# A change to a kernel

A Trainium2 kernel in Tile. Each change is traced through the code before it is run; then its result is given, and at the end why.

## The inputs

From the reference program:

~~~python
D_MODEL = 1024
BATCH = 1
SEQ = 2048
DEPTH = 1
DEC_BATCH = 8
DEC_SEQ = 4
PAST_LEN = 8192
PAGE_SIZE = 128
HG_HEADS = 4
HG_DK = 128
HG_DV = 128
HG_FWIDTH = HG_HEADS * HG_DK
HG_WIDTH = HG_HEADS * HG_DV
HG_CHUNK = 64
N_Q = 8
N_KV = 2
HEAD_DIM = 64
GROUP = N_Q // N_KV
WINDOW = 128
ROT_DIM = HEAD_DIM // 4
ROPE_THETA = 500000.0
SWA_WIDTH = N_Q * HEAD_DIM
D_FF = 4 * D_MODEL
EPS = 1e-6
NEG_INF = -1e30
IN_SPLITS = (HG_FWIDTH, HG_FWIDTH, HG_WIDTH, HG_WIDTH, SWA_WIDTH, N_KV * HEAD_DIM, N_KV * HEAD_DIM, D_MODEL, D_MODEL)
D_IN = sum(IN_SPLITS)
kernel_name = "hgrn2_swa_sink_gated_hybrid_step"
_drawn_inputs = setup_inputs
def setup_inputs(seed: int = 0) -> dict:
    key = jax.random.key(seed)
    ks = jax.random.split(key, 18)
    f32 = jnp.float32
    wb = min(WINDOW, PAST_LEN)
    nrm = lambda k, s, sc: jax.random.normal(k, s, f32) * sc
    return {
        "x_prompt": nrm(ks[0], (BATCH, SEQ, D_MODEL), 1.0),
        "x_sample": nrm(ks[1], (DEC_BATCH, DEC_SEQ, D_MODEL), 1.0),
        "cache_swa_k": nrm(ks[2], (DEPTH, DEC_BATCH, wb, N_KV, HEAD_DIM), 1.0),
        "cache_swa_v": nrm(ks[3], (DEPTH, DEC_BATCH, wb, N_KV, HEAD_DIM), 1.0),
        "state_hgrn": nrm(ks[4], (DEPTH, DEC_BATCH, HG_HEADS, HG_DK, HG_DV), 0.3),
        "w_in": nrm(ks[5], (DEPTH, D_MODEL, D_IN), D_MODEL ** -0.5),
        "hgrn_lb_logits": nrm(ks[6], (DEPTH + 1, HG_FWIDTH), 0.5),
        "hgrn_norm_w": 1.0 + nrm(ks[7], (DEPTH, HG_HEADS, HG_DV), 0.02),
        "sinks": nrm(ks[8], (DEPTH, N_Q), 1.0),
        "w_up_a": nrm(ks[9], (DEPTH, HG_WIDTH, D_MODEL), HG_WIDTH ** -0.5),
        "w_up_b": nrm(ks[10], (DEPTH, SWA_WIDTH, D_MODEL), SWA_WIDTH ** -0.5),
        "w_o": nrm(ks[11], (DEPTH, D_MODEL, D_MODEL), D_MODEL ** -0.5),
        "norm1_w": 1.0 + nrm(ks[12], (DEPTH, D_MODEL), 0.02),
        "norm2_w": 1.0 + nrm(ks[13], (DEPTH, D_MODEL), 0.02),
        "w_ff1": nrm(ks[14], (DEPTH, D_MODEL, D_FF), D_MODEL ** -0.5),
        "w_ff2": nrm(ks[15], (DEPTH, D_FF, D_MODEL), D_FF ** -0.5),
        "normf_w": 1.0 + nrm(ks[16], (D_MODEL,), 0.02),
    }
def setup_inputs(seed=0):
    import zlib
    import numpy as np
    out = dict(_drawn_inputs(seed))
    spreads = {}
    factors = {'hgrn_norm_w': 21.727,
     'sinks': 200.0,
     'norm2_w': 8.612,
     'normf_w': 23.457,
     'w_up_b': 5.098}
    for name, (base, spread) in spreads.items():
        noise = np.random.default_rng([zlib.crc32(name.encode()), seed]).standard_normal(out[name].shape)
        drawn = base * np.exp(spread * noise) if base else spread * noise
        out[name] = __import__('jax').numpy.asarray(drawn.astype(out[name].dtype))
    for name, factor in factors.items():
        out[name] = (out[name] * factor).astype(out[name].dtype)
    return out
~~~

## The kernel

This version passes the check below. Parts that the changes do not touch are left out, as marked.

~~~python
from contextlib import ExitStack
import concourse.bass as bass
import concourse.tile as tile
from concourse import mybir
from concourse._compat import with_exitstack
F32 = mybir.dt.float32
F32R = mybir.dt.float32r
BF16 = mybir.dt.bfloat16
U8 = mybir.dt.uint8
AF = mybir.ActivationFunctionType
ALU = mybir.AluOpType
AX = mybir.AxisListType
PSUM = bass.MemoryType.PSUM
P = 128
D = 1024
KD = D // P
HH = 4
NQ = 8
NKV = 2
HD = 64
G = NQ // NKV
SW = NQ * HD
W = 128
DFF = 4 * D
EPS = 1e-6
NEG = -1e30
DB = 8
DS = 4
NS = DB * DS
BT = 512
GC = 256
C_HQ, C_HF, C_HI, C_HG, C_SQ, C_GA, C_GB = 0, 512, 1024, 1536, 2048, 2816, 3840
LEVELS = (1, 2, 4, 8, 16, 32, 64)
def F(ap):
    return ap.bitcast(F32)
# ... lines 36 to 42 left out
):
    nc = tc.nc
    SEQ = x_p.shape[1]
    xp, xs = x_p[0], x_s.rearrange("b q d -> (b q) d")
    yp, ys = y_p[0], y_s.rearrange("b q d -> (b q) d")
    w_in, w_ua, w_ub, w_o, w1, w2 = w_in[0], w_ua[0], w_ub[0], w_o[0], w1[0], w2[0]
    bt = min(BT, SEQ)
    nblk = SEQ // bt
    ncb = bt // P
    TM = bt + NS
    NTM = ncb + 1
    cp = ctx.enter_context(tc.tile_pool(name="cp", bufs=1))
    big = ctx.enter_context(tc.tile_pool(name="big", bufs=1))
    wp = ctx.enter_context(tc.tile_pool(name="wp", bufs=1))
    wk = ctx.enter_context(tc.tile_pool(name="wk", bufs=1))
    pp = ctx.enter_context(tc.tile_pool(name="pp", bufs=1, space=PSUM))
    def psum(tag, bufs, name):
        return pp.tile([P, 512], F32, tag=tag, bufs=bufs, name=name)
    def mm_ps(name):
        return psum("mm", 3, name)
    def tp_ps(name):
        return psum("tp", 2, name)
    def hg_ps(name):
        return psum("hg", 2, name)
    def sw_ps(name):
        return psum("sw", 1, name)
    def t4(name, dt=F32):
        return wk.tile([P, 1024], dt, tag="t4", bufs=3, name=name)
    def t2(name):
        return wk.tile([P, 512], F32, tag="t2", bufs=3, name=name)
    def small(name, n, bufs=4):
        return wk.tile([P, n], F32, tag=f"s{n}", bufs=bufs, name=name)
    cf = cp.tile([P, c_f32.shape[1]], F32, name="cf")
# ... lines 76 to 82 left out
    cu = cp.tile([P, c_msk.shape[1]], U8, name="cu")
# ... lines 84 to 89 left out
    rot = cp.tile([P, SEQ // P + 1, 32], F32, name="rot")
    nc.gpsimd.dma_start(rot, c_rot.rearrange("p (c r) -> p c r", r=32))
    neg = cp.tile([P, 1], F32, name="neg")
    nc.gpsimd.memset(neg, NEG)
    rows = wk.tile([P, P], F32, tag="t4", bufs=3, name="rows")
# ... lines 95 to 100 left out
    cols = cp.tile([P, 28], F32, name="cols")
    nc.scalar.copy(cols, rp[:, 0:28])
    n1c, n2c, l0, l1 = cols[:, 0:8], cols[:, 8:16], cols[:, 16:20], cols[:, 20:24]
    lbw = cp.tile([P, 6, HH], F32, name="lbw")
# ... lines 105 to 114 left out
    hn5 = cp.tile([P, HH], F32, name="hn5")
    nc.vector.tensor_scalar(hn5, cols[:, 24:28], 0.5, None, ALU.mult)
    snk = cp.tile([P, NQ], F32, name="snk")
    nc.gpsimd.dma_start(snk, sinks[0].partition_broadcast(P))
    st = cp.tile([P, HH, P], F32, name="state")
    v_last = cp.tile([P, P], F32, name="v_last")
    def unit(parts, a, name):
        raw = wp.tile([P, 1024], F32, tag="raw", bufs=3, name="r_" + name)
        raw3 = raw.rearrange("p (a b) -> p a b", a=a)
        for (p0, p1, src) in parts:
            nc.sync.dma_start(raw3[p0:p1], src)
        wh = wp.tile([P, 1024], F32R, tag="wh", bufs=4, name="h_" + name)
        wl = wp.tile([P, 1024], F32R, tag="wl", bufs=4, name="l_" + name)
        nc.scalar.copy(wh, raw)
        nc.vector.tensor_tensor(wl, raw, F(wh), ALU.subtract)
        return wh.rearrange("p (a b) -> p a b", a=a), wl.rearrange("p (a b) -> p a b", a=a)
    def unit_rows(w, k0, a, c0, nc_, name):
        src = w[k0 * P:(k0 + a) * P, c0:c0 + nc_].rearrange("(k p) c -> p k c", p=P)
        return unit([(0, P, src)], a, name)
    def gemm_T(ps, n, wts, acts, t0):
        nk = len(wts)
        for k in range(nk):
            wh, wl = wts[k]
            xh, xl = acts[k]
            rh = xh[:, t0:t0 + n]
            rl = xl[:, t0:t0 + n]
            nc.tensor.matmul(ps[:, 0:n], wh, rh, start=(k == 0), stop=False)
            nc.tensor.matmul(ps[:, 0:n], wh, rl, start=False, stop=False)
            nc.tensor.matmul(ps[:, 0:n], wl, rh, start=False, stop=(k == nk - 1))
    def gemm_N(ps, n, wts, acts, r0, nr):
        nk = len(wts)
        for k in range(nk):
            wh, wl = wts[k]
            xh, xl = acts[k]
            lh = xh[:, r0:r0 + nr]
            ll = xl[:, r0:r0 + nr]
            nc.tensor.matmul(ps[0:nr, 0:n], lh, wh, start=(k == 0), stop=False)
            nc.tensor.matmul(ps[0:nr, 0:n], lh, wl, start=False, stop=False)
            nc.tensor.matmul(ps[0:nr, 0:n], ll, wh, start=False, stop=(k == nk - 1))
    def rstd_of(dst, ssq, n):
        nc.gpsimd.tensor_scalar(dst, ssq, 1.0 / n, EPS, ALU.mult, ALU.add)
        w = dst.shape[1]
        nc.gpsimd.tensor_tensor(dst, dst, negh[0:dst.shape[0]].broadcast_to([dst.shape[0], w]), ALU.pow)
    def sum_sq(dst, src, n):
        junk = wk.tile([P, 1024], BF16, tag="junk", bufs=1, name="junk")
        nc.scalar.activation(junk[0:src.shape[0], 0:n], src, AF.Square, accum_out=dst)
    def norm_to_T(src, hsrc, nr, r0, dstH, dstL, wcol, name):
        ssq = small("ss_" + name, 1)
        sum_sq(ssq[0:nr], src[0:nr, :], D)
        rs = small("rs_" + name, 1)
        rstd_of(rs[0:nr], ssq[0:nr], D)
        nc.vector.tensor_scalar(hsrc[0:nr, :], src[0:nr, :], rs[0:nr, 0:1], None, ALU.mult)
        for half in range(2):
            tp = tp_ps(f"tp_{name}_{half}")
            for kk in range(4):
                k = half * 4 + kk
                nc.tensor.transpose(tp[:, kk * P:kk * P + nr], hsrc[0:nr, k * P:(k + 1) * P], ident[0:nr, 0:nr])
            for kk in range(4):
                k = half * 4 + kk
                o = dstH[:, k, r0:r0 + nr]
                nc.scalar.activation(o, tp[:, kk * P:kk * P + nr], AF.Copy, scale=wcol[:, k:k + 1])
                nc.vector.scalar_tensor_tensor(dstL[:, k, r0:r0 + nr], tp[:, kk * P:kk * P + nr], wcol[:, k:k + 1], F(o), ALU.mult, ALU.subtract)
    def split_out(dh, dl, src):
        nc.scalar.copy(dh, src)
        nc.vector.tensor_tensor(dl, src, F(dh), ALU.subtract)
    kt_prev = None
    for bi in range(nblk):
        smp = bi == nblk - 1
        ns = NS if smp else 0
        T = bt + ns
        pt0 = bi * bt
        B = f"b{bi}"
        if not smp:
            segs = [(0, T)]
        elif T > 512:
            segs = [(0, ns + 256), (ns + 256, 256)]
        else:
            segs = [(0, T)]
        tiles = ([("s", 0, NS, -1)] if smp else []) + [("p", ns + c * P, P, c) for c in range(ncb)]
        def pieces(s0_, n):
            out = []
            if smp and s0_ < NS:
                out.append(("s", 0, NS, 0))
                if n > NS:
                    out.append(("p", NS, n - NS, s0_ + NS - NS))
            else:
                out.append(("p", 0, n, s0_ - ns))
            return out
        pa = bi % 2
        def tA(par, dt, name):
            return big.tile([P, 16 * TM], dt, tag=f"A{par}", name=name)
        def tB(dt, name):
            return big.tile([P, max(4 * TM + 512 * ncb, 8 * TM)], dt, tag="B", bufs=2, name=name)
        def tC(dt, name):
            return big.tile([P, 1024 * NTM], dt, tag="C", name=name)
        hT_t = tA(pa, F32R, "hT_" + B)
        hT = hT_t[:, 0:16 * T].rearrange("p (s k t) -> p s k t", s=2, k=KD)
        hTH, hTL = hT[:, 0], hT[:, 1]
        for (kind, r0, nr, c) in tiles:
            xt = t4(f"x_{B}_{c}")
            src = xs if kind == "s" else xp[pt0 + c * P:pt0 + (c + 1) * P, :]
            nc.sync.dma_start(xt[0:nr, :], src)
            norm_to_T(xt, xt, nr, r0, hTH, hTL, n1c, f"a{B}{c}")
        h_acts = [(hTH[:, k, :], hTL[:, k, :]) for k in range(KD)]
        Wt = tA(1 - pa, F32, "W_" + B)
        n4 = 4 * bt
        qW = Wt[:, 0:n4].rearrange("p (h t) -> p h t", h=HH)
        kW = Wt[:, n4:2 * n4].rearrange("p (h t) -> p h t", h=HH)
        fW = Wt[:, 2 * n4:3 * n4].rearrange("p (h t) -> p h t", h=HH)
        aW = Wt[:, 3 * n4:4 * n4].rearrange("p (h t) -> p h t", h=HH)
        sW = Wt[:, 4 * n4:4 * n4 + 16 * NS].rearrange("p (x h t) -> p x h t", x=4, h=HH)
        qS, kS, fS, aS = (sW[:, i] for i in range(4))
        SV = tB(F32, "SV_" + B)
        qT = SV[:, 0:4 * T].rearrange("p (g t) -> p g t", g=G)
        vN = SV[:, 4 * TM:4 * TM + 512 * ncb].rearrange("p (c e) -> p c e", e=512)
        if smp:
            vS = wk.tile([NS, 512], F32, tag="vS", name="vS")
        def colT(c0, h, name, fn):
            wh, wl = unit_rows(w_in, 0, KD, c0 + h * P, P, name)
            for (t0, n) in segs:
                ps = mm_ps(f"ps_{name}_{t0}")
                gemm_T(ps, n, [(wh[:, k, :], wl[:, k, :]) for k in range(KD)], h_acts, t0)
                for (kind, o, ln, d0) in pieces(t0, n):
                    fn(ps[:, o:o + ln], kind, d0, ln, h)
        def ev_f(ps, kind, d0, ln, h):
            fx, kx = (fS, kS) if kind == "s" else (fW, kW)
            fo, ko = fx[:, h, d0:d0 + ln], kx[:, h, d0:d0 + ln]
            nc.scalar.activation(fo, ps, AF.Tanh, scale=0.5)
            nc.vector.tensor_scalar(fo, fo, f_b[:, h:h + 1], f_a[:, h:h + 1], ALU.mult, ALU.add)
            nc.vector.tensor_scalar(ko, fo, -1.0, 1.0, ALU.mult, ALU.add)
        def ev_q(ps, kind, d0, ln, h):
            qx = qS if kind == "s" else qW
            nc.scalar.copy(qx[:, h, d0:d0 + ln], ps)
        def ev_g(ps, kind, d0, ln, h):
            gx = fS if kind == "s" else fW
            go = gx[:, h, d0:d0 + ln]
            tg = t2(f"tg_{B}_{h}_{d0}_{kind}")
            nc.scalar.activation(tg[:, 0:ln], ps, AF.Tanh, scale=0.5)
            nc.scalar.activation(go, ps, AF.Copy, scale=hn5[:, h:h + 1])
            nc.vector.scalar_tensor_tensor(go, tg[:, 0:ln], 1.0, go, ALU.add, ALU.mult)
        for h in range(HH):
            colT(C_HQ, h, f"hq{B}{h}", ev_q)
        for h in range(HH):
            colT(C_HF, h, f"hf{B}{h}", ev_f)
        def colN(c0, name, fn):
            us = [unit_rows(w_in, 4 * i, 4, c0, 256, f"{name}{i}") for i in range(2)]
            wts = [(us[k // 4][0][:, k % 4, :], us[k // 4][1][:, k % 4, :]) for k in range(KD)]
            for (kind, r0, nr, c) in tiles:
                ps = mm_ps(f"ps_{name}_{c}")
                gemm_N(ps, 256, wts, h_acts, r0, nr)
                fn(ps[0:nr, 0:256], kind, c, nr)
        for gq in range(2):
            def ev_v(ps, kind, c, nr, gq=gq):
                o = vS[:, gq * 256:(gq + 1) * 256] if kind == "s" else vN[:, c, gq * 256:(gq + 1) * 256]
                nc.scalar.copy(o, ps)
            colN(C_HI + gq * 256, f"hi{B}{gq}", ev_v)
        def hgrn_levels(q, k, f, at, levels, nt, L, name):
            nch = max(nt // L, 1)
            ni = HH * nch
            def chv(x, h, c):
                return x[:, h, c * L:(c + 1) * L]
            dgs = []
            per = 512 // L
            for i0 in range(0, ni, per):
                dg = hg_ps(f"dg_{name}_{i0}")
                for i in range(i0, min(i0 + per, ni)):
                    h, c = divmod(i, nch)
                    nc.tensor.matmul(dg[0:L, (i - i0) * L:(i - i0 + 1) * L], chv(k, h, c), chv(q, h, c), start=True, stop=True)
                dgs.append(dg)
            for j, dg in enumerate(dgs):
                cnt = min(per, ni - j * per)
                nh = cnt // nch
                nc.vector.tensor_tensor(
                    at[0:L, j * nh:(j + 1) * nh, :].rearrange("p h (c t) -> p h c t", t=L),
                    dg[0:L, 0:cnt * L].rearrange("p (h c t) -> p h c t", h=nh, t=L),
                    ident[0:L, 0:L].unsqueeze(1).unsqueeze(1).broadcast_to([L, nh, nch, L]), ALU.mult)
            nc.vector.tensor_tensor(q, q, f, ALU.mult)
            gcur = f
            for li, m in enumerate(levels):
                a = nt // (2 * m)
                q5 = q.rearrange("p h (a two m) -> p h a two m", two=2, m=m)
                k5 = k.rearrange("p h (a two m) -> p h a two m", two=2, m=m)
                g4 = gcur.rearrange("p h (a two) -> p h a two", two=2)
                lv = hg_ps(f"lv_{name}_{m}")
                hl = L // 2
                for i in range(ni):
                    h, c = divmod(i, nch)
                    ac = L // (2 * m)
                    nc.tensor.matmul(
                        lv[0:L, i * hl:(i + 1) * hl].rearrange("p (a m) -> p a m", m=m),
                        chv(k, h, c), q5[:, h, c * ac:(c + 1) * ac, 1, :], start=True, stop=True)
                gl = g4[:, :, :, 0].unsqueeze(3).broadcast_to([P, HH, a, m])
                gr = g4[:, :, :, 1].unsqueeze(3).broadcast_to([P, HH, a, m])
                nc.vector.tensor_tensor(q5[:, :, :, 1, :], q5[:, :, :, 1, :], gl, ALU.mult)
                nc.vector.tensor_tensor(k5[:, :, :, 0, :], k5[:, :, :, 0, :], gr, ALU.mult)
                gn = wk.tile([P, HH, a], F32, tag=f"g{a}", bufs=1, name=f"g_{name}_{m}")
                nc.vector.tensor_tensor(gn, g4[:, :, :, 0], g4[:, :, :, 1], ALU.mult)
                gcur = gn
                lm = lmask[0:L, li * 64:li * 64 + hl].rearrange("p (a m) -> p a m", m=m)
                for c in range(nch):
                    nc.vector.copy_predicated(
                        chv(at, slice(None), c)[0:L].rearrange("p h (a two m) -> p h a two m", two=2, m=m)[:, :, :, 1, :],
                        lm.unsqueeze(1).broadcast_to([L, HH, L // (2 * m), m]),
                        lv[0:L, 0:ni * hl].rearrange("p (h c a m) -> p h c a m", c=nch, h=HH, m=m)[:, :, c])
            return gcur
        hres = []
        gc = min(GC, bt)
        for gi in range(bt // gc):
            sl = slice(gi * gc, (gi + 1) * gc)
            hres.append(hgrn_levels(qW[:, :, sl], kW[:, :, sl], fW[:, :, sl], aW[:, :, sl], LEVELS, gc, P, f"{B}g{gi}"))
        if smp:
            sres = hgrn_levels(qS, kS, fS, aS, LEVELS[:2], NS, NS, f"{B}s")
        qkv = tC(F32, "qkv_" + B)[:, 0:len(tiles) * 768].rearrange("p (c e) -> p c e", e=768)
        for gq in range(3):
            def ev_qkv(ps, kind, c, nr, gq=gq):
                ti = c if kind == "p" else ncb
                if gq < 2:
                    nc.scalar.activation(
                        qkv[0:nr, ti, 0:512].rearrange("p (g v d) -> p g v d", g=G, v=NKV)[:, :, gq, :],
                        ps.rearrange("p (g d) -> p g d", g=G), AF.Copy, scale=HD ** -0.5)
                else:
                    nc.scalar.copy(qkv[0:nr, ti, 512:768], ps)
            colN(C_SQ + gq * 256, f"sq{B}{gq}", ev_qkv)
        ob_t = tB(F32R, "ob_" + B)
        ob = ob_t[:, 0:8 * T].rearrange("p (s k t) -> p s k t", s=2, k=4)
        def rotary_T(ti, nr, rr, r0, name):
            v = qkv[0:nr, ti, 0:640].rearrange("p (h d) -> p h d", d=HD)
            x16, xa, xb = v[:, :, 0:16], v[:, :, 0:8], v[:, :, 8:16]
            cc = rr[0:nr, 0:16].unsqueeze(1).broadcast_to([nr, 10, 16])
            sa = rr[0:nr, 16:24].unsqueeze(1).broadcast_to([nr, 10, 8])
            sb = rr[0:nr, 24:32].unsqueeze(1).broadcast_to([nr, 10, 8])
            r1 = small("r1_" + name, 160, 1)[0:nr].rearrange("p (h d) -> p h d", d=16)
            nc.gpsimd.tensor_tensor(r1[:, :, 0:8], xb, sa, ALU.mult)
            nc.gpsimd.tensor_tensor(r1[:, :, 8:16], xa, sb, ALU.mult)
            nc.gpsimd.tensor_tensor(x16, x16, cc, ALU.mult)
            nc.gpsimd.tensor_tensor(x16, x16, r1, ALU.add)
            tp = tp_ps("qT_" + name)
            for g in range(G):
                nc.tensor.transpose(tp[:, g * P:g * P + nr], qkv[0:nr, ti, g * P:(g + 1) * P], ident[0:nr, 0:nr])
            nc.scalar.copy(qT[:, :, r0:r0 + nr], tp.rearrange("p (g t) -> p g t", g=G)[:, :, 0:nr])
            tk = tp_ps("kT_" + name)
            nc.tensor.transpose(tk[:, 0:nr], qkv[0:nr, ti, 512:640], ident[0:nr, 0:nr])
            kt = wk.tile([P, P], F32, tag="kt", bufs=4, name="kt_" + name)
            nc.scalar.copy(kt[:, 0:nr], tk[:, 0:nr])
            return kt
        v_prev = v_last
        for c in range(ncb):
            cg = bi * ncb + c
            r0 = ns + c * P
            N = f"{B}c{c}"
            kt = rotary_T(c, P, rot[:, cg, :], r0, N)
            v_cur = qkv[:, c, 640:768]
            if cg == SEQ // P - 1:
                nc.sync.dma_start(nkp[0, 0].rearrange("t v d -> t (v d)"), qkv[:, c, 512:640])
                nc.sync.dma_start(nvp[0, 0].rearrange("t v d -> t (v d)"), v_cur)
            s = t4("s_" + N)
            s3 = s.rearrange("p (h j) -> p h j", h=NQ)
            nj = 1 if cg == 0 else 2
            for hp in range(4):
                sp = sw_ps(f"sp_{N}_{hp}")
                sp4 = sp.rearrange("p (j h k) -> p j h k", j=2, h=2)
                for j in range(2):
                    h = hp * 2 + j
                    kv, g = divmod(h, G)
                    pr = slice(kv * HD, (kv + 1) * HD)
                    nc.tensor.matmul(sp4[:, 0, j, :], qT[pr, g, r0:r0 + P], kt[pr, :], start=True, stop=True)
                    if nj == 2:
                        nc.tensor.matmul(sp4[:, 1, j, :], qT[pr, g, r0:r0 + P], kt_prev[pr, :], start=True, stop=True)
                sh = s3[:, hp * 2:hp * 2 + 2, :]
                nc.scalar.copy(sh, sp4[:, 0])
                if nj == 2:
                    other = sp4[:, 1]
# ... lines 387 to 399 left out
            nc.vector.tensor_tensor(sm, sm, es, ALU.add)
            nc.vector.reciprocal(sm, sm)
            nc.gpsimd.tensor_tensor(s3, s3, sm.unsqueeze(2).broadcast_to([P, NQ, P]), ALU.mult)
            po = sw_ps(f"po_{N}")
            for kv in range(NKV):
                tp = tp_ps(f"pT_{N}_{kv}")
                for g in range(G):
                    nc.tensor.transpose(tp[:, g * P:(g + 1) * P], s3[:, kv * G + g, :], ident)
                pc = t4(f"pc_{N}_{kv}")
                tp3 = tp.rearrange("p (g t) -> p g t", g=G)
                nc.vector.tensor_tensor(pc[:, 0:512].rearrange("p (g t) -> p g t", g=G), tp3, m_cur.unsqueeze(1).broadcast_to([P, G, P]), ALU.mult)
                o = po[kv * HD:(kv + 1) * HD, :]
                nc.tensor.matmul(o, v_cur[:, kv * HD:(kv + 1) * HD], pc[:, 0:512], start=True, stop=(nj == 1))
                if nj == 2:
                    nc.vector.tensor_tensor(pc[:, 512:1024].rearrange("p (g t) -> p g t", g=G), tp3, m_prev.unsqueeze(1).broadcast_to([P, G, P]), ALU.mult)
                    nc.tensor.matmul(o, v_prev[:, kv * HD:(kv + 1) * HD], pc[:, 512:1024], start=False, stop=True)
            split_out(ob[:, 0, :, r0:r0 + P], ob[:, 1, :, r0:r0 + P], po.rearrange("p (g t) -> p g t", g=G))
            kt_prev = kt
            v_prev = v_cur
        if not smp:
            nc.gpsimd.tensor_copy(v_last, v_prev)
        if smp:
            kt = rotary_T(ncb, NS, rot[:, SEQ // P, :], 0, "smp")
            nc.sync.dma_start(nks[0].rearrange("b w v d -> b w (v d)")[:, 0:W - DS, :], ck[0].rearrange("b w v d -> b w (v d)")[:, DS:W, :])
            nc.sync.dma_start(nvs[0].rearrange("b w v d -> b w (v d)")[:, 0:W - DS, :], cv[0].rearrange("b w v d -> b w (v d)")[:, DS:W, :])
# ... lines 425 to 436 left out
            qbd = wk.tile([P, DB * 144], F32, tag="qbd", name="qbd")
            nc.gpsimd.memset(qbd, 0.0)
            qs = wk.tile([P, P], F32, tag="kt", bufs=4, name="qs")
# ... lines 440 to 484 left out
            nc.scalar.copy(pos[:, 0:P].rearrange("p (g b q) -> p g b q", b=DB, g=G), po[:, 0:P].rearrange("p (b g q) -> p g b q", b=DB, g=G))
            split_out(ob[:, 0, :, 0:NS], ob[:, 1, :, 0:NS], pos[:, 0:P].rearrange("p (g t) -> p g t", g=G))
        for h in range(HH):
            colT(C_HG, h, f"hg{B}{h}", ev_g)
        oa_t = tC(F32R, "oa_" + B)
        oa = oa_t[:, 0:8 * T].rearrange("p (s k t) -> p s k t", s=2, k=4)
        def hgrn_out(ops, nr, gx, g0, r0, name):
            ssq = small("oss_" + name, 4)
            for h in range(HH):
                sum_sq(ssq[0:nr, h:h + 1], ops[0:nr, h * P:(h + 1) * P], P)
            rs = small("ors_" + name, 4)
            rstd_of(rs[0:nr], ssq[0:nr], P)
            on = t2("on_" + name)
            nc.vector.tensor_tensor(
                on[0:nr].rearrange("p (h e) -> p h e", h=HH), ops[0:nr].rearrange("p (h e) -> p h e", h=HH),
                rs[0:nr].unsqueeze(2).broadcast_to([nr, HH, P]), ALU.mult)
            tp = tp_ps("oT_" + name)
            for h in range(HH):
                nc.tensor.transpose(tp[:, h * P:h * P + nr], on[0:nr, h * P:(h + 1) * P], ident[0:nr, 0:nr])
            go = gx[:, :, g0:g0 + nr]
            nc.vector.tensor_tensor(go, tp.rearrange("p (h t) -> p h t", h=HH)[:, :, 0:nr], go, ALU.mult)
            split_out(oa[:, 0, :, r0:r0 + nr], oa[:, 1, :, r0:r0 + nr], go)
        def k_natural(kx, k0, nr, name):
            tp = tp_ps("kn_" + name)
            for h in range(HH):
                nc.tensor.transpose(tp[0:nr, h * P:(h + 1) * P], kx[:, h, k0:k0 + nr], ident)
            kn = t2("kn_" + name)
            nc.scalar.copy(kn[0:nr], tp[0:nr])
            return kn
        for c in range(ncb):
            cg = bi * ncb + c
            N = f"{B}o{c}"
            gch = gc // P
            gl = hres[c // gch]
            cc = c % gch
            ops = hg_ps("o_" + N)
            for h in range(HH):
# ... lines 522 to 525 left out
            ups = hg_ps("u_" + N)
# ... lines 527 to 533 left out
            hgrn_out(ops, P, fW, c * P, ns + c * P, N)
        if smp:
            nc.sync.dma_start(nsp[0, 0].rearrange("h d e -> d h e"), st)
            gl = sres
            kn = k_natural(kS, 0, NS, "smp")
            ops = hg_ps("o_smp")
            qb = wk.tile([P, HH, DB * 36], F32, tag="qbd", name="qb")
# ... lines 541 to 543 left out
            for h in range(HH):
# ... lines 545 to 556 left out
                for half in range(2):
                    ups = sw_ps(f"us_{h}_{half}")
                    nc.tensor.matmul(ups, kn[0:NS, h * P:(h + 1) * P], vb[0:NS, half * 512:(half + 1) * 512], start=True, stop=True)
                    nc.vector.tensor_tensor(S0[:, half * 512:(half + 1) * 512], S0[:, half * 512:(half + 1) * 512], ups, ALU.add)
                nc.sync.dma_start(nss[0].rearrange("b h d e -> d h b e")[:, h], S03)
            hgrn_out(ops, NS, fS, 0, 0, "smp")
        m_t = tA(1 - pa, F32R, "m_" + B)
        mT = m_t[:, 0:16 * T].rearrange("p (s k t) -> p s k t", s=2, k=KD)
        a_acts = [(oa[:, 0, k, :], oa[:, 1, k, :]) for k in range(4)]
        b_acts = [(ob[:, 0, k, :], ob[:, 1, k, :]) for k in range(4)]
        for j in range(KD):
            if j % 2 == 0:
                ub = unit(
                    [(kv * HD, (kv + 1) * HD, w_ub[kv * 256:(kv + 1) * 256, j * P:j * P + 256].rearrange("(k p) c -> p k c", p=HD)) for kv in range(NKV)],
                    4, f"ub{B}{j}")
                ua = unit_rows(w_ua, 0, 4, j * P, 256, f"ua{B}{j}")
            js = slice((j % 2) * P, (j % 2 + 1) * P)
            gb = unit_rows(w_in, 0, KD, C_GB + j * P, P, f"gb{B}{j}")
            ga = unit_rows(w_in, 0, KD, C_GA + j * P, P, f"ga{B}{j}")
            for (t0, n) in segs:
                N = f"{B}{j}_{t0}"
                tt = t4("tt_" + N)
                for (gu, uu, acts, o, z) in ((gb, ub, b_acts, 0, "b"), (ga, ua, a_acts, 512, "a")):
                    ps = mm_ps(f"g{z}_" + N)
                    gemm_T(ps, n, [(gu[0][:, k, :], gu[1][:, k, :]) for k in range(KD)], h_acts, t0)
                    th = tt[:, o:o + n]
                    nc.scalar.activation(th, ps[:, 0:n], AF.Tanh, scale=0.5)
                    ps = mm_ps(f"y{z}_" + N)
                    gemm_T(ps, n, [(uu[0][:, k, js], uu[1][:, k, js]) for k in range(4)], acts, t0)
                    nc.vector.scalar_tensor_tensor(th, th, 1.0, ps[:, 0:n], ALU.add, ALU.mult)
                nc.gpsimd.tensor_tensor(tt[:, 0:n], tt[:, 0:n], tt[:, 512:512 + n], ALU.add)
                split_out(mT[:, 0, j, t0:t0 + n], mT[:, 1, j, t0:t0 + n], tt[:, 0:n])
        y = tC(F32, "y_" + B).rearrange("p (c e) -> p c e", e=D)
        for (kind, r0, nr, c) in tiles:
            ti = c if kind == "p" else ncb
            src = xs if kind == "s" else xp[pt0 + c * P:pt0 + (c + 1) * P, :]
            nc.sync.dma_start(y[0:nr, ti, :], src)
        m_acts = [(mT[:, 0, k, :], mT[:, 1, k, :]) for k in range(KD)]
        for cg in range(4):
            us = [unit_rows(w_o, 4 * i, 4, cg * 256, 256, f"wo{B}{cg}{i}") for i in range(2)]
            wts = [(us[k // 4][0][:, k % 4, :], us[k // 4][1][:, k % 4, :]) for k in range(KD)]
            for (kind, r0, nr, c) in tiles:
                ti = c if kind == "p" else ncb
                ps = mm_ps(f"wo{B}{cg}_{c}")
                gemm_N(ps, 256, wts, m_acts, r0, nr)
                yo = y[0:nr, ti, cg * 256:(cg + 1) * 256]
                nc.vector.scalar_tensor_tensor(yo, ps[0:nr, 0:256], 0.5, yo, ALU.mult, ALU.add)
        h2_t = tA(pa, F32R, "h2_" + B)
        h2 = h2_t[:, 0:16 * T].rearrange("p (s k t) -> p s k t", s=2, k=KD)
        for (kind, r0, nr, c) in tiles:
            ti = c if kind == "p" else ncb
            ht = t4(f"h2_{B}_{c}")
            norm_to_T(y[:, ti, :], ht, nr, r0, h2[:, 0], h2[:, 1], n2c, f"f{B}{c}")
        h2_acts = [(h2[:, 0, k, :], h2[:, 1, k, :]) for k in range(KD)]
        for fb in range(8):
            u_t = tB(F32R, f"u_{B}{fb}")
            u = u_t[:, 0:8 * T].rearrange("p (s k t) -> p s k t", s=2, k=4)
            for kk in range(4):
                cc = fb * 4 + kk
                wh, wl = unit_rows(w1, 0, KD, cc * P, P, f"f1{B}{cc}")
                for (t0, n) in segs:
                    N = f"{B}{cc}_{t0}"
                    ps = mm_ps("f1_" + N)
                    gemm_T(ps, n, [(wh[:, k, :], wl[:, k, :]) for k in range(KD)], h2_acts, t0)
                    r = t2("r_" + N)
# ... lines 622 to 638 left out
        for (kind, r0, nr, c) in tiles:
# ... lines 640 to 647 left out
_INS = ["x_prompt", "x_sample", "cache_swa_k", "cache_swa_v", "state_hgrn", "w_in", "hgrn_lb_logits", "hgrn_norm_w",
        "sinks", "w_up_a", "w_up_b", "w_o", "norm1_w", "norm2_w", "w_ff1", "w_ff2", "normf_w"]
_OUTS = ["y_prompt", "y_sample", "new_k_prompt", "new_v_prompt", "new_s_prompt", "new_k_sample", "new_v_sample", "new_s_sample"]
# ... lines 651 to 679 left out
def _shapes(a):
    xp, xs, ck, s0 = a["x_prompt"], a["x_sample"], a["cache_swa_k"], a["state_hgrn"]
    return [xp.shape, xs.shape, (1, 1, W, NKV, HD), (1, 1, W, NKV, HD), (1, 1, HH, P, P), ck.shape, ck.shape, s0.shape]
def build(inputs):
    import numpy as np
    import concourse.bacc as bacc
    nc = bacc.Bacc("TRN2", target_bir_lowering=False, num_devices=1)
    arrays = {n: np.ascontiguousarray(inputs[n]) for n in _INS}
    arrays.update(_constants(arrays["x_prompt"].shape[1]))
    args = [nc.dram_tensor(n, a.shape, mybir.dt.from_np(a.dtype), kind="ExternalInput").ap() for n, a in arrays.items()]
    for n, s in zip(_OUTS, _shapes(arrays)):
        args.append(nc.dram_tensor("out_" + n, s, F32, kind="ExternalOutput").ap())
    with tile.TileContext(nc) as tc:
        tile_hybrid_step(tc, *args)
    return nc, arrays
def kernel(**inputs):
    from concourse.bass_utils import run_bass_kernel_spmd
    nc, arrays = build(inputs)
    r = run_bass_kernel_spmd(nc, [arrays], core_ids=[0])
    return tuple(r.results[0]["out_" + n] for n in _OUTS)
~~~

## The check

Each version is built for the chip and then run in the instruction-level simulator with its race detector on. The run must end, and the outputs must be finite and agree with the reference within bounds. A version can fail by a data race, a semaphore race, a deadlock, NaN or inf, wrong values, a read of memory that it has not written, or a refusal by the build. The simulator fills memory that was never written with NaN and refuses most reads of bytes that still belong to an earlier tile. Tile gives a tile its slot at its first write; tiles of one tag take their slots in the order in which the code first writes them, while other ready work may be reordered; a deadlock over slots is found when the kernel is built.

## Change 1, to the kernel above

~~~diff
--- before.py
+++ after.py
@@ -59,13 +59,13 @@
     def psum(tag, bufs, name):
         return pp.tile([P, 512], F32, tag=tag, bufs=bufs, name=name)
     def mm_ps(name):
-        return psum("mm", 3, name)
+        return psum("mm", 2, name)
     def tp_ps(name):
         return psum("tp", 2, name)
     def hg_ps(name):
         return psum("hg", 2, name)
     def sw_ps(name):
-        return psum("sw", 1, name)
+        return psum("sw", 2, name)
     def t4(name, dt=F32):
         return wk.tile([P, 1024], dt, tag="t4", bufs=3, name=name)
     def t2(name):
@@ -178,19 +178,40 @@
         nc.scalar.copy(dh, src)
         nc.vector.tensor_tensor(dl, src, F(dh), ALU.subtract)
     kt_prev = None
-    for bi in range(nblk):
+    def geometry(bi):
         smp = bi == nblk - 1
         ns = NS if smp else 0
         T = bt + ns
+        if T > 256:
+            h0 = ns + bt // 2
+            halves = [(0, h0), (h0, T - h0)]
+        else:
+            halves = [(0, T)]
+        segs = halves if T > 512 else [(0, T)]
+        tiles = ([("s", 0, NS, -1)] if smp else []) + [("p", ns + c * P, P, c) for c in range(ncb)]
+        return smp, ns, T, segs, halves, tiles
+    def tA(par, dt, name):
+        return big.tile([P, 16 * TM], dt, tag=f"A{par}", name=name)
+    def start_T(bi):
+        T = geometry(bi)[2]
+        return tA(bi % 2, F32R, f"hT_b{bi}")[:, 0:16 * T].rearrange("p (s k t) -> p s k t", s=2, k=KD)
+    def load_T(bi, i, hT):
+        tiles = geometry(bi)[5]
+        if i >= len(tiles):
+            return
+        kind, r0, nr, c = tiles[i]
+        xt = t4(f"x_b{bi}_{c}")
+        src = xs if kind == "s" else xp[bi * bt + c * P:bi * bt + (c + 1) * P, :]
+        nc.sync.dma_start(xt[0:nr, :], src)
+        norm_to_T(xt, xt, nr, r0, hT[:, 0], hT[:, 1], n1c, f"ab{bi}{c}")
+    hT_next = start_T(0)
+    for i in range(ncb + 1):
+        load_T(0, i, hT_next)
+    for bi in range(nblk):
+        hT_cur = hT_next
+        smp, ns, T, segs, halves, tiles = geometry(bi)
         pt0 = bi * bt
         B = f"b{bi}"
-        if not smp:
-            segs = [(0, T)]
-        elif T > 512:
-            segs = [(0, ns + 256), (ns + 256, 256)]
-        else:
-            segs = [(0, T)]
-        tiles = ([("s", 0, NS, -1)] if smp else []) + [("p", ns + c * P, P, c) for c in range(ncb)]
         def pieces(s0_, n):
             out = []
             if smp and s0_ < NS:
@@ -201,20 +222,11 @@
                 out.append(("p", 0, n, s0_ - ns))
             return out
         pa = bi % 2
-        def tA(par, dt, name):
-            return big.tile([P, 16 * TM], dt, tag=f"A{par}", name=name)
-        def tB(dt, name):
-            return big.tile([P, max(4 * TM + 512 * ncb, 8 * TM)], dt, tag="B", bufs=2, name=name)
+        def tB(i, dt, name):
+            return big.tile([P, max(4 * TM + 512 * ncb, 8 * TM)], dt, tag=f"B{i}", name=name)
         def tC(dt, name):
             return big.tile([P, 1024 * NTM], dt, tag="C", name=name)
-        hT_t = tA(pa, F32R, "hT_" + B)
-        hT = hT_t[:, 0:16 * T].rearrange("p (s k t) -> p s k t", s=2, k=KD)
-        hTH, hTL = hT[:, 0], hT[:, 1]
-        for (kind, r0, nr, c) in tiles:
-            xt = t4(f"x_{B}_{c}")
-            src = xs if kind == "s" else xp[pt0 + c * P:pt0 + (c + 1) * P, :]
-            nc.sync.dma_start(xt[0:nr, :], src)
-            norm_to_T(xt, xt, nr, r0, hTH, hTL, n1c, f"a{B}{c}")
+        hTH, hTL = hT_cur[:, 0], hT_cur[:, 1]
         h_acts = [(hTH[:, k, :], hTL[:, k, :]) for k in range(KD)]
         Wt = tA(1 - pa, F32, "W_" + B)
         n4 = 4 * bt
@@ -222,9 +234,10 @@
         kW = Wt[:, n4:2 * n4].rearrange("p (h t) -> p h t", h=HH)
         fW = Wt[:, 2 * n4:3 * n4].rearrange("p (h t) -> p h t", h=HH)
         aW = Wt[:, 3 * n4:4 * n4].rearrange("p (h t) -> p h t", h=HH)
+        aflat = Wt[:, 3 * n4:4 * n4] if n4 >= 2048 else wk.tile([P, 2048], F32, tag="aflat", name="aflat" + B)
         sW = Wt[:, 4 * n4:4 * n4 + 16 * NS].rearrange("p (x h t) -> p x h t", x=4, h=HH)
         qS, kS, fS, aS = (sW[:, i] for i in range(4))
-        SV = tB(F32, "SV_" + B)
+        SV = tB(0, F32, "SV_" + B)
         qT = SV[:, 0:4 * T].rearrange("p (g t) -> p g t", g=G)
         vN = SV[:, 4 * TM:4 * TM + 512 * ncb].rearrange("p (c e) -> p c e", e=512)
         if smp:
@@ -252,10 +265,6 @@
             nc.scalar.activation(tg[:, 0:ln], ps, AF.Tanh, scale=0.5)
             nc.scalar.activation(go, ps, AF.Copy, scale=hn5[:, h:h + 1])
             nc.vector.scalar_tensor_tensor(go, tg[:, 0:ln], 1.0, go, ALU.add, ALU.mult)
-        for h in range(HH):
-            colT(C_HQ, h, f"hq{B}{h}", ev_q)
-        for h in range(HH):
-            colT(C_HF, h, f"hf{B}{h}", ev_f)
         def colN(c0, name, fn):
             us = [unit_rows(w_in, 4 * i, 4, c0, 256, f"{name}{i}") for i in range(2)]
             wts = [(us[k // 4][0][:, k % 4, :], us[k // 4][1][:, k % 4, :]) for k in range(KD)]
@@ -263,12 +272,7 @@
                 ps = mm_ps(f"ps_{name}_{c}")
                 gemm_N(ps, 256, wts, h_acts, r0, nr)
                 fn(ps[0:nr, 0:256], kind, c, nr)
-        for gq in range(2):
-            def ev_v(ps, kind, c, nr, gq=gq):
-                o = vS[:, gq * 256:(gq + 1) * 256] if kind == "s" else vN[:, c, gq * 256:(gq + 1) * 256]
-                nc.scalar.copy(o, ps)
-            colN(C_HI + gq * 256, f"hi{B}{gq}", ev_v)
-        def hgrn_levels(q, k, f, at, levels, nt, L, name):
+        def hgrn_levels(q, k, f, at, levels, nt, L, name, res):
             nch = max(nt // L, 1)
             ni = HH * nch
             def chv(x, h, c):
@@ -290,6 +294,7 @@
                     ident[0:L, 0:L].unsqueeze(1).unsqueeze(1).broadcast_to([L, nh, nch, L]), ALU.mult)
             nc.vector.tensor_tensor(q, q, f, ALU.mult)
             gcur = f
+            yield True
             for li, m in enumerate(levels):
                 a = nt // (2 * m)
                 q5 = q.rearrange("p h (a two m) -> p h a two m", two=2, m=m)
@@ -316,14 +321,8 @@
                         chv(at, slice(None), c)[0:L].rearrange("p h (a two m) -> p h a two m", two=2, m=m)[:, :, :, 1, :],
                         lm.unsqueeze(1).broadcast_to([L, HH, L // (2 * m), m]),
                         lv[0:L, 0:ni * hl].rearrange("p (h c a m) -> p h c a m", c=nch, h=HH, m=m)[:, :, c])
-            return gcur
-        hres = []
-        gc = min(GC, bt)
-        for gi in range(bt // gc):
-            sl = slice(gi * gc, (gi + 1) * gc)
-            hres.append(hgrn_levels(qW[:, :, sl], kW[:, :, sl], fW[:, :, sl], aW[:, :, sl], LEVELS, gc, P, f"{B}g{gi}"))
-        if smp:
-            sres = hgrn_levels(qS, kS, fS, aS, LEVELS[:2], NS, NS, f"{B}s")
+                yield True
+            res.append(gcur)
         qkv = tC(F32, "qkv_" + B)[:, 0:len(tiles) * 768].rearrange("p (c e) -> p c e", e=768)
         for gq in range(3):
             def ev_qkv(ps, kind, c, nr, gq=gq):
@@ -335,7 +334,7 @@
                 else:
                     nc.scalar.copy(qkv[0:nr, ti, 512:768], ps)
             colN(C_SQ + gq * 256, f"sq{B}{gq}", ev_qkv)
-        ob_t = tB(F32R, "ob_" + B)
+        ob_t = tB(1, F32R, "ob_" + B)
         ob = ob_t[:, 0:8 * T].rearrange("p (s k t) -> p s k t", s=2, k=4)
         def rotary_T(ti, nr, rr, r0, name):
             v = qkv[0:nr, ti, 0:640].rearrange("p (h d) -> p h d", d=HD)
@@ -357,18 +356,22 @@
             kt = wk.tile([P, P], F32, tag="kt", bufs=4, name="kt_" + name)
             nc.scalar.copy(kt[:, 0:nr], tk[:, 0:nr])
             return kt
-        v_prev = v_last
-        for c in range(ncb):
+        kts = {-1: kt_prev}
+        vs_ = {-1: v_last}
+        ss_ = {}
+        def swa_scores(c):
             cg = bi * ncb + c
             r0 = ns + c * P
             N = f"{B}c{c}"
             kt = rotary_T(c, P, rot[:, cg, :], r0, N)
-            v_cur = qkv[:, c, 640:768]
+            kts[c] = kt
+            vs_[c] = qkv[:, c, 640:768]
             if cg == SEQ // P - 1:
                 nc.sync.dma_start(nkp[0, 0].rearrange("t v d -> t (v d)"), qkv[:, c, 512:640])
-                nc.sync.dma_start(nvp[0, 0].rearrange("t v d -> t (v d)"), v_cur)
-            s = t4("s_" + N)
+                nc.sync.dma_start(nvp[0, 0].rearrange("t v d -> t (v d)"), vs_[c])
+            s = aflat[:, (c % 2) * 1024:(c % 2 + 1) * 1024]
             s3 = s.rearrange("p (h j) -> p h j", h=NQ)
+            ss_[c] = s3
             nj = 1 if cg == 0 else 2
             for hp in range(4):
                 sp = sw_ps(f"sp_{N}_{hp}")
@@ -379,7 +382,7 @@
                     pr = slice(kv * HD, (kv + 1) * HD)
                     nc.tensor.matmul(sp4[:, 0, j, :], qT[pr, g, r0:r0 + P], kt[pr, :], start=True, stop=True)
                     if nj == 2:
-                        nc.tensor.matmul(sp4[:, 1, j, :], qT[pr, g, r0:r0 + P], kt_prev[pr, :], start=True, stop=True)
+                        nc.tensor.matmul(sp4[:, 1, j, :], qT[pr, g, r0:r0 + P], kts[c - 1][pr, :], start=True, stop=True)
                 sh = s3[:, hp * 2:hp * 2 + 2, :]
                 nc.scalar.copy(sh, sp4[:, 0])
                 if nj == 2:
@@ -400,6 +403,12 @@
             nc.vector.tensor_tensor(sm, sm, es, ALU.add)
             nc.vector.reciprocal(sm, sm)
             nc.gpsimd.tensor_tensor(s3, s3, sm.unsqueeze(2).broadcast_to([P, NQ, P]), ALU.mult)
+        def swa_values(c):
+            cg = bi * ncb + c
+            r0 = ns + c * P
+            N = f"{B}c{c}"
+            nj = 1 if cg == 0 else 2
+            s3 = ss_[c]
             po = sw_ps(f"po_{N}")
             for kv in range(NKV):
                 tp = tp_ps(f"pT_{N}_{kv}")
@@ -409,15 +418,19 @@
                 tp3 = tp.rearrange("p (g t) -> p g t", g=G)
                 nc.vector.tensor_tensor(pc[:, 0:512].rearrange("p (g t) -> p g t", g=G), tp3, m_cur.unsqueeze(1).broadcast_to([P, G, P]), ALU.mult)
                 o = po[kv * HD:(kv + 1) * HD, :]
-                nc.tensor.matmul(o, v_cur[:, kv * HD:(kv + 1) * HD], pc[:, 0:512], start=True, stop=(nj == 1))
+                nc.tensor.matmul(o, vs_[c][:, kv * HD:(kv + 1) * HD], pc[:, 0:512], start=True, stop=(nj == 1))
                 if nj == 2:
                     nc.vector.tensor_tensor(pc[:, 512:1024].rearrange("p (g t) -> p g t", g=G), tp3, m_prev.unsqueeze(1).broadcast_to([P, G, P]), ALU.mult)
-                    nc.tensor.matmul(o, v_prev[:, kv * HD:(kv + 1) * HD], pc[:, 512:1024], start=False, stop=True)
+                    nc.tensor.matmul(o, vs_[c - 1][:, kv * HD:(kv + 1) * HD], pc[:, 512:1024], start=False, stop=True)
             split_out(ob[:, 0, :, r0:r0 + P], ob[:, 1, :, r0:r0 + P], po.rearrange("p (g t) -> p g t", g=G))
-            kt_prev = kt
-            v_prev = v_cur
+        for c in range(ncb + 1):
+            if c < ncb:
+                swa_scores(c)
+            if c > 0:
+                swa_values(c - 1)
+        kt_prev = kts[ncb - 1]
         if not smp:
-            nc.gpsimd.tensor_copy(v_last, v_prev)
+            nc.gpsimd.tensor_copy(v_last, vs_[ncb - 1])
         if smp:
             kt = rotary_T(ncb, NS, rot[:, SEQ // P, :], 0, "smp")
             nc.sync.dma_start(nks[0].rearrange("b w v d -> b w (v d)")[:, 0:W - DS, :], ck[0].rearrange("b w v d -> b w (v d)")[:, DS:W, :])
@@ -485,9 +498,27 @@
             nc.scalar.copy(pos[:, 0:P].rearrange("p (g b q) -> p g b q", b=DB, g=G), po[:, 0:P].rearrange("p (b g q) -> p g b q", b=DB, g=G))
             split_out(ob[:, 0, :, 0:NS], ob[:, 1, :, 0:NS], pos[:, 0:P].rearrange("p (g t) -> p g t", g=G))
         for h in range(HH):
+            colT(C_HQ, h, f"hq{B}{h}", ev_q)
+        for h in range(HH):
+            colT(C_HF, h, f"hf{B}{h}", ev_f)
+        for gq in range(2):
+            def ev_v(ps, kind, c, nr, gq=gq):
+                o = vS[:, gq * 256:(gq + 1) * 256] if kind == "s" else vN[:, c, gq * 256:(gq + 1) * 256]
+                nc.scalar.copy(o, ps)
+            colN(C_HI + gq * 256, f"hi{B}{gq}", ev_v)
+        gc = min(GC, bt)
+        gens, hres, sres = [], [], []
+        for gi in range(bt // gc):
+            sl = slice(gi * gc, (gi + 1) * gc)
+            res = []
+            hres.append(res)
+            gens.append(hgrn_levels(qW[:, :, sl], kW[:, :, sl], fW[:, :, sl], aW[:, :, sl], LEVELS, gc, P, f"{B}g{gi}", res))
+        if smp:
+            gens.append(hgrn_levels(qS, kS, fS, aS, LEVELS[:2], NS, NS, f"{B}s", sres))
+        while gens:
+            gens = [g for g in gens if next(g, None) is not None]
+        for h in range(HH):
             colT(C_HG, h, f"hg{B}{h}", ev_g)
-        oa_t = tC(F32R, "oa_" + B)
-        oa = oa_t[:, 0:8 * T].rearrange("p (s k t) -> p s k t", s=2, k=4)
         def hgrn_out(ops, nr, gx, g0, r0, name):
             ssq = small("oss_" + name, 4)
             for h in range(HH):
@@ -503,7 +534,6 @@
                 nc.tensor.transpose(tp[:, h * P:h * P + nr], on[0:nr, h * P:(h + 1) * P], ident[0:nr, 0:nr])
             go = gx[:, :, g0:g0 + nr]
             nc.vector.tensor_tensor(go, tp.rearrange("p (h t) -> p h t", h=HH)[:, :, 0:nr], go, ALU.mult)
-            split_out(oa[:, 0, :, r0:r0 + nr], oa[:, 1, :, r0:r0 + nr], go)
         def k_natural(kx, k0, nr, name):
             tp = tp_ps("kn_" + name)
             for h in range(HH):
@@ -515,7 +545,7 @@
             cg = bi * ncb + c
             N = f"{B}o{c}"
             gch = gc // P
-            gl = hres[c // gch]
+            gl = hres[c // gch][0]
             cc = c % gch
             ops = hg_ps("o_" + N)
             for h in range(HH):
@@ -534,7 +564,7 @@
             hgrn_out(ops, P, fW, c * P, ns + c * P, N)
         if smp:
             nc.sync.dma_start(nsp[0, 0].rearrange("h d e -> d h e"), st)
-            gl = sres
+            gl = sres[0]
             kn = k_natural(kS, 0, NS, "smp")
             ops = hg_ps("o_smp")
             qb = wk.tile([P, HH, DB * 36], F32, tag="qbd", name="qb")
@@ -560,61 +590,77 @@
                     nc.vector.tensor_tensor(S0[:, half * 512:(half + 1) * 512], S0[:, half * 512:(half + 1) * 512], ups, ALU.add)
                 nc.sync.dma_start(nss[0].rearrange("b h d e -> d h b e")[:, h], S03)
             hgrn_out(ops, NS, fS, 0, 0, "smp")
-        m_t = tA(1 - pa, F32R, "m_" + B)
-        mT = m_t[:, 0:16 * T].rearrange("p (s k t) -> p s k t", s=2, k=KD)
-        a_acts = [(oa[:, 0, k, :], oa[:, 1, k, :]) for k in range(4)]
         b_acts = [(ob[:, 0, k, :], ob[:, 1, k, :]) for k in range(4)]
+        pb = tC(F32, "pb_" + B)[:, 0:KD * T].rearrange("p (k t) -> p k t", k=KD)
+        def gate(c0, j, uu, acts, dst, z):
+            js = slice((j % 2) * P, (j % 2 + 1) * P)
+            gu = unit_rows(w_in, 0, KD, c0 + j * P, P, f"g{z}{B}{j}")
+            for (t0, n) in segs:
+                N = f"{z}{B}{j}_{t0}"
+                o = dst(j, t0, n)
+                ps = mm_ps("g" + N)
+                gemm_T(ps, n, [(gu[0][:, k, :], gu[1][:, k, :]) for k in range(KD)], h_acts, t0)
+                nc.scalar.activation(o, ps[:, 0:n], AF.Tanh, scale=0.5)
+                ps = mm_ps("y" + N)
+                gemm_T(ps, n, [(uu[0][:, k, js], uu[1][:, k, js]) for k in range(4)], acts, t0)
+                nc.vector.scalar_tensor_tensor(o, o, 1.0, ps[:, 0:n], ALU.add, ALU.mult)
+                yield t0, n, o
         for j in range(KD):
             if j % 2 == 0:
                 ub = unit(
                     [(kv * HD, (kv + 1) * HD, w_ub[kv * 256:(kv + 1) * 256, j * P:j * P + 256].rearrange("(k p) c -> p k c", p=HD)) for kv in range(NKV)],
                     4, f"ub{B}{j}")
+            for _ in gate(C_GB, j, ub, b_acts, lambda j, t0, n: pb[:, j, t0:t0 + n], "b"):
+                pass
+        oa_t = tB(1, F32R, "oa_" + B)
+        oa = oa_t[:, 0:8 * T].rearrange("p (s k t) -> p s k t", s=2, k=4)
+        for h in range(HH):
+            for (gx, t0, n) in ([(fS, 0, NS)] if smp else []) + [(fW, ns, bt)]:
+                split_out(oa[:, 0, h, t0:t0 + n], oa[:, 1, h, t0:t0 + n], gx[:, h, 0:n])
+        a_acts = [(oa[:, 0, k, :], oa[:, 1, k, :]) for k in range(4)]
+        m_t = tA(1 - pa, F32R, "m_" + B)
+        mT = m_t[:, 0:16 * T].rearrange("p (s k t) -> p s k t", s=2, k=KD)
+        for j in range(KD):
+            if j % 2 == 0:
                 ua = unit_rows(w_ua, 0, 4, j * P, 256, f"ua{B}{j}")
-            js = slice((j % 2) * P, (j % 2 + 1) * P)
-            gb = unit_rows(w_in, 0, KD, C_GB + j * P, P, f"gb{B}{j}")
-            ga = unit_rows(w_in, 0, KD, C_GA + j * P, P, f"ga{B}{j}")
-            for (t0, n) in segs:
-                N = f"{B}{j}_{t0}"
-                tt = t4("tt_" + N)
-                for (gu, uu, acts, o, z) in ((gb, ub, b_acts, 0, "b"), (ga, ua, a_acts, 512, "a")):
-                    ps = mm_ps(f"g{z}_" + N)
-                    gemm_T(ps, n, [(gu[0][:, k, :], gu[1][:, k, :]) for k in range(KD)], h_acts, t0)
-                    th = tt[:, o:o + n]
-                    nc.scalar.activation(th, ps[:, 0:n], AF.Tanh, scale=0.5)
-                    ps = mm_ps(f"y{z}_" + N)
-                    gemm_T(ps, n, [(uu[0][:, k, js], uu[1][:, k, js]) for k in range(4)], acts, t0)
-                    nc.vector.scalar_tensor_tensor(th, th, 1.0, ps[:, 0:n], ALU.add, ALU.mult)
-                nc.gpsimd.tensor_tensor(tt[:, 0:n], tt[:, 0:n], tt[:, 512:512 + n], ALU.add)
-                split_out(mT[:, 0, j, t0:t0 + n], mT[:, 1, j, t0:t0 + n], tt[:, 0:n])
+            for t0, n, o in gate(C_GA, j, ua, a_acts, lambda j, t0, n: t2(f"ta_{B}{j}_{t0}")[:, 0:n], "a"):
+                nc.gpsimd.tensor_tensor(o, o, pb[:, j, t0:t0 + n], ALU.add)
+                split_out(mT[:, 0, j, t0:t0 + n], mT[:, 1, j, t0:t0 + n], o)
         y = tC(F32, "y_" + B).rearrange("p (c e) -> p c e", e=D)
         for (kind, r0, nr, c) in tiles:
             ti = c if kind == "p" else ncb
             src = xs if kind == "s" else xp[pt0 + c * P:pt0 + (c + 1) * P, :]
             nc.sync.dma_start(y[0:nr, ti, :], src)
         m_acts = [(mT[:, 0, k, :], mT[:, 1, k, :]) for k in range(KD)]
-        for cg in range(4):
-            us = [unit_rows(w_o, 4 * i, 4, cg * 256, 256, f"wo{B}{cg}{i}") for i in range(2)]
-            wts = [(us[k // 4][0][:, k % 4, :], us[k // 4][1][:, k % 4, :]) for k in range(KD)]
-            for (kind, r0, nr, c) in tiles:
-                ti = c if kind == "p" else ncb
-                ps = mm_ps(f"wo{B}{cg}_{c}")
-                gemm_N(ps, 256, wts, m_acts, r0, nr)
-                yo = y[0:nr, ti, cg * 256:(cg + 1) * 256]
-                nc.vector.scalar_tensor_tensor(yo, ps[0:nr, 0:256], 0.5, yo, ALU.mult, ALU.add)
         h2_t = tA(pa, F32R, "h2_" + B)
         h2 = h2_t[:, 0:16 * T].rearrange("p (s k t) -> p s k t", s=2, k=KD)
-        for (kind, r0, nr, c) in tiles:
-            ti = c if kind == "p" else ncb
-            ht = t4(f"h2_{B}_{c}")
-            norm_to_T(y[:, ti, :], ht, nr, r0, h2[:, 0], h2[:, 1], n2c, f"f{B}{c}")
+        for (t0, n) in halves:
+            part = [t for t in tiles if t0 <= t[1] < t0 + n]
+            for cg in range(4):
+                us = [unit_rows(w_o, 4 * i, 4, cg * 256, 256, f"wo{B}{t0}{cg}{i}") for i in range(2)]
+                wts = [(us[k // 4][0][:, k % 4, :], us[k // 4][1][:, k % 4, :]) for k in range(KD)]
+                for (kind, r0, nr, c) in part:
+                    ti = c if kind == "p" else ncb
+                    ps = mm_ps(f"wo{B}{cg}_{c}")
+                    gemm_N(ps, 256, wts, m_acts, r0, nr)
+                    yo = y[0:nr, ti, cg * 256:(cg + 1) * 256]
+                    nc.vector.scalar_tensor_tensor(yo, ps[0:nr, 0:256], 0.5, yo, ALU.mult, ALU.add)
+            for (kind, r0, nr, c) in part:
+                ti = c if kind == "p" else ncb
+                ht = t4(f"h2_{B}_{c}")
+                norm_to_T(y[:, ti, :], ht, nr, r0, h2[:, 0], h2[:, 1], n2c, f"f{B}{c}")
         h2_acts = [(h2[:, 0, k, :], h2[:, 1, k, :]) for k in range(KD)]
+        if bi + 1 < nblk:
+            hT_next = start_T(bi + 1)
         for fb in range(8):
-            u_t = tB(F32R, f"u_{B}{fb}")
+            if bi + 1 < nblk and fb >= 3:
+                load_T(bi + 1, fb - 3, hT_next)
+            u_t = tB(fb % 2, F32R, f"u_{B}{fb}")
             u = u_t[:, 0:8 * T].rearrange("p (s k t) -> p s k t", s=2, k=4)
             for kk in range(4):
                 cc = fb * 4 + kk
                 wh, wl = unit_rows(w1, 0, KD, cc * P, P, f"f1{B}{cc}")
-                for (t0, n) in segs:
+                for (t0, n) in (halves if fb == 0 else segs):
                     N = f"{B}{cc}_{t0}"
                     ps = mm_ps("f1_" + N)
                     gemm_T(ps, n, [(wh[:, k, :], wl[:, k, :]) for k in range(KD)], h2_acts, t0)
~~~

### Trace

1. The diff, hunk by hunk.
- PSUM tags: `mm` 3 to 2 banks, `sw` 1 to 2.
- `geometry`, `start_T`, `load_T`: `hT` for the next block is built ahead, in tag `A{bi % 2}`; `x` tiles in `t4`.
- `tB` takes an index: tags `B0` and `B1`, one slot each. The normalisation loop at block start goes.
- `aflat` is a view of `Wt[:, 3*n4:4*n4]`, used for the attention scores.
- The hq, hf and hi projections move behind the attention.
- `hgrn_levels` becomes a generator with `yield True`; its result goes to `res`.
- Attention splits into `swa_scores(c)` and `swa_values(c-1)`.
- The generators of both prompt groups and the sample run round robin. `oa` leaves tag C.
- `gl` becomes `hres[c // gch][0]` and `sres[0]`.
- Gates: `pb` in tag C, `oa` in `B1`, `m` in `A{1-pa}`; `w_o` runs per half; `u` alternates `B0`/`B1`; `load_T` runs from `fb >= 3`.

2. PSUM: 2+2+2+2 = 8 slots of `[P, 512]` F32, 2 KiB each, so 8 banks. The Trainium skill's PSUM page gives 8 banks per partition, so it fits.

3. Geometry. SEQ = 2048, bt = 512, nblk = 4, ncb = 4. Blocks 0 to 2 have T = 512 and `halves` [(0,256),(256,256)], with one segment of 512. Block 3 has T = 544, h0 = 288, and segments (0,288),(288,256). Tiles at r0 0, 32, 160 fall in the first half, and 288, 416 in the second. `load_T` at fb 3..7 takes i = 0..4: four tiles for a prompt block (i = 4 returns), five for block 3. All of `hT` is written.

4. Are the A tags ordered? Block 0: hT in A0, W in A1, m in A1, h2 in A0, then hT_b1 in A1. The splits of `oa` read fW and fS before m is first written. The `ga` GEMMs read hT before h2 is written, and `w_o` reads m before hT_b1 is written at fb = 3. Block 1 puts W in A0 after the feed-forward has read h2. Each predecessor's last access precedes its successor in code, so these turnovers close.

5. Tags B and C. SV in B0 is read by the hgrn output before u0; ob in B1 is read by the `b` gates before oa, and oa before u1. In C, qkv, pb and y follow each other with each last read earlier in code. pb takes 8*544 = 4352 of 1024*5 = 5120 columns. These close.

6. Does `aflat` clash with aW? n4 = 2048, so it is columns 6144..8191, exactly aW. scores(0) uses half 0, scores(1) half 1, values(0) reads half 0, then scores(2) rewrites half 0. The diagonal product writes aW only after the attention, and Tile tracks that inside one tile. `vs_[-1]` is `v_last`, copied after the previous block's attention; block 0 chunk 0 has nj = 1, so `kts[-1]` = None is not indexed. Closed.

7. Round robin and the hg banks. Each generator step allocates its dg or lv tiles and issues their readers before yielding. A prompt group has ni = 8, per = 4, so two dg tiles fit two slots. An lv holds 8*64 = 512 columns. No hg tile is held across a yield by its generator.

8. What is held across a yield is `gn`: `tag=f"g{a}", bufs=1`, with a = nt/(2m). Prompt groups, nt = 256, use g128, g64, g32, g16, g8, g4, g2. The sample, nt = 32 with m = 1 and 2, uses g16 and g8. First question: does g1's g128 lock against g0's? g1's write waits for g0's readers in the next round. Those (`gl`, `gr` and `gn` products at m = 2) need g0's q, k, g128, an hg bank and the g64 slot. The intervening lv tile of g1 is released by its matmuls and `copy_predicated`, none of which reads g1's new gn. Tile may issue that ready work first. So this one can clear.

9. Second question: the sample's g8. Order of first writes in block 3:
- Round 0: dg of g0, g1, s.
- Round 1: g128 (g0), g128 (g1), g16 (s).
- Round 2: g64, g64, g8 (s). This is the sample's final `gcur`; the next resume appends it to `sres`.
- Round 3: g32, g32; s finishes.
- Round 4, m = 8: g16, g16; the sample's g16 was read in round 2, so it is free.
- Round 5, m = 16, a = 256/32 = 8: g8 (g0), then g8 (g1).
Tag g8 has one slot, and the sample's tile takes it first. g0's g8 must wait until the last reader of `sres[0]` is done. In the old order the prompt groups finished g8 before the sample ran at all.

10. When is `sres[0]` read? `gl = sres[0]` stands in the final `if smp:`, after the chunk loop over c. The lines using it (545 to 556) are left out. What is printed around them: `kn = k_natural(kS, ...)` takes a `tp` tile, `ops = hg_ps("o_smp")` an hg tile, and `ups` uses kn and is added into S0, which is stored per head.

11. Can those instructions go before g0's g8? Round 6 (m = 32) multiplies q and k by halves of g8, so it blocks. lv at m = 64 reads those products and blocks too. hg tiles are first written in code order, so `o_b3o0` follows lv m = 64 and `o_smp` follows every chunk's `o_` and `u_`. Likewise `kn_smp` in tag tp follows the prompt chunks' `kn_` transposes of kW, which read k after its last level. So kn, o_smp and each `ups` of the sample cannot start before g0 passes g8.

12. Could the gl reads alone run early and free the slot? gl is the state decay, a = 8 being one value per sample sequence. The old state must feed `o_smp` before an in-place decay of S0 overwrites it, and `o_smp` is blocked. Even if the decay came first, there are four heads, and S0 has to be recycled after `ups` and the store if it has fewer than four slots; its tag is in the left-out lines. Only all four reads being free of o_smp, kn and recycling would escape.

13. The cycle: g0's g8 waits for the sample's g8 to be released; that release waits for the sample output; the sample output waits for hg and tp tiles behind the prompt chunks; the chunks wait for g0's levels 32 and 64, which wait for g0's g8. It arises only in block 3, but the whole kernel is scheduled at build.

14. Remaining places. Gate `a` writes `t2` columns 0:n, n at most 512. `fb == 0` uses `halves`, at most 288 wide. The generator filter ends on None after `res.append`, so `hres[..][0]` and `sres[0]` exist.

15. Weighing. Tags A, B, C, `aflat` and PSUM close. The one fault is the single-slot tag `g8`, shared across interleaved generators with the sample's long-lived final product first. Forecast: a slot deadlock found at the build, with the remaining doubt in the left-out readers of `gl`.

Verdict before the run: it deadlocks (chance of passing: 7 in 100).

### Result

The version deadlocked.

~~~text
DeadlockException: Deadlock detected!
Tile vb_1_20040 (needed by I-20041, InstTensorTensor from kernel.py::582) is waiting for a slot of tag 't4' of pool 'wk' (bufs=3); all of that tag's slots are held by S0_0_20008, S0_1_20029, vb_0_20019.
Tile g_b3g0_16_19462 (needed by I-19463, InstTensorTensor from kernel.py::316) is waiting for a slot of tag 'g8' of pool 'wk' (bufs=1); all of that tag's slots are held by g_b3s_2_19388.
Tile g_b3g1_8_19447 (needed by I-19448, InstTensorTensor from kernel.py::316) is waiting for a slot of tag 'g16' of pool 'wk' (bufs=1); all of that tag's slots are held by g_b3g0_8_19432.
Tile y_b3_21623 (needed by I-21624, InstDMACopy from kernel.py::633) is waiting for a slot of tag 'C' of pool 'big' (bufs=1); all of that tag's slots are held by pb_b3_20112.
Tile h_gab32_21049 (needed by I-21051, InstTensorCopy from kernel.py::128) is waiting for a slot of tag 'wh' of pool 'wp' (bufs=4); all of that tag's slots are held by h_gab30_20855, h_gab31_20949, h_uab30_20849, h_uab32_21043.
Tile r_gab34_21241 (needed by I-21242, InstDMACopy from kernel.py::125) is waiting for a slot of tag 'raw' of pool 'wp' (bufs=3); all of that tag's slots are held by r_gab32_21047, r_gab33_21141, r_uab34_21235.
If the tiles on a line above must be live at the same time, raise bufs= for their tag or give some of them another tag.
  line 743, in kernel: nc, arrays = build(inputs)
  line 738, in build: with tile.TileContext(nc) as tc:
~~~

## Trying a fix

Steps 9 to 13 found this: `g_b3s_2_19388`, the sample's final product, fills the one slot of `g8` that `g_b3g0_16_19462` needs. The waits on `g16`, `t4`, `C`, `wh` and `raw` follow. The final sample product needs a tag that prompts no longer use.

~~~diff
--- before.py
+++ after.py
@@ -313,5 +313,6 @@
                 nc.vector.tensor_tensor(q5[:, :, :, 1, :], q5[:, :, :, 1, :], gl, ALU.mult)
                 nc.vector.tensor_tensor(k5[:, :, :, 0, :], k5[:, :, :, 0, :], gr, ALU.mult)
-                gn = wk.tile([P, HH, a], F32, tag=f"g{a}", bufs=1, name=f"g_{name}_{m}")
+                ga = GC // 2 if L == NS and m == levels[-1] else a
+                gn = wk.tile([P, HH, a], F32, tag=f"g{ga}", bufs=1, name=f"g_{name}_{m}")
                 nc.vector.tensor_tensor(gn, g4[:, :, :, 0], g4[:, :, :, 1], ALU.mult)
                 gcur = gn
~~~

The sample's m = 2 product goes to `g128`, whose prompt tiles are both last read before it in code; no later tile uses that tag. `g8` then serves only the prompts, with no added SBUF. Each prompt `g2` is also kept, but group 1's write can wait for chunks 0 and 1, which do not need it. A value error that the deadlock hid remains possible. Chance of passing: 88 in 100.

The patched version passed the check.

The run confirms that the slot was the fault: with `ga` naming another tag, block 3 is scheduled and the values agree; the patched version was not run on a chip. The patch cures the fault and keeps the round robin. It adds one wait: the sample's m = 2 product now waits for group 1's readers of `g128`. A separate tag for the sample's final product would avoid that wait, for 128 more bytes per partition.

## Why change 1 failed

The rule, from the check: a tile gets a slot of its tag at its first write, and tiles of one tag are first written in code order. A tag with one slot therefore closes a cycle when the tile in it is read last by work that needs the next tile. Before the change `hgrn_levels` ran to its end for each prompt group before the sample's call began, so both prompt tiles of 8 columns per head came first, and nothing after the sample's product wanted its tag.

On a chip. The build stops while the instructions are being ordered, so no program exists and nothing reaches a chip.

The trace in hindsight. Step 9 decided it, and steps 11 and 13 hold as well. Step 12 left open whether the `gl` reads could all run early; they rest on left-out lines, and the result settles that the slot was not freed. The message's `t4` line shows `S0_0`, `S0_1` and `vb_0` holding all three slots while `vb_1` waits, which bears out the recycling that step 12 suspected. Step 8's finding that the prompt groups' own sharing can clear is borne out by the patched version, in which both groups still share their tags, the held `g2` included.

To carry over. When sequential calls become interleaved generators, list every tag computed from a shape, find which callers produce the same tag, and compare its slots with the tiles held at once. Then check whether the last reader of a held tile depends on a tile that waits for its slot. A returned tile read after the other callers finish is safe when, as with group 0's `g2`, its readers do not need the tile that waits.
